# A change to a kernel

A Trainium2 kernel in raw Bass for eight cores. Each change is traced through the code before it is run; then its result is given, and at the end why.

## The inputs

From the reference program:

~~~python
D_MODEL = 1024
BATCH = 8
SEQ = 2048
DEPTH = 2
DEC_BATCH = 128
DEC_SEQ = 8
PAST_LEN = 16384
D_MIX = D_MODEL
D_A = D_MIX // 2
A_HEADS = 8
A_HEAD_DIM = D_A // A_HEADS
CHUNK = 128
D_B = D_MIX // 4
CONV_B = 31
D_C = D_MIX - D_A - D_B
CONV_C = 3
D_IN = 2 * D_A + 2 * D_B + 3 * D_C
D_FF = 4 * D_MODEL
EPS = 1e-6
def setup_inputs(seed: int = 0) -> dict:
    key = jax.random.key(seed)
    ks = jax.random.split(key, 24)
    nrm = lambda k, shp, sc: jax.random.normal(k, shp, jnp.float32) * sc
    return {
        "x_prompt": nrm(ks[0], (BATCH, SEQ, D_MODEL), 1.0),
        "x_sample": nrm(ks[1], (DEC_BATCH, DEC_SEQ, D_MODEL), 1.0),
        "state_conv_b": nrm(ks[2], (DEPTH, DEC_BATCH, CONV_B - 1, D_B), 0.5),
        "state_conv_c": nrm(ks[3], (DEPTH, DEC_BATCH, CONV_C - 1, D_C), 0.5),
        "norm1_g": 1.0 + nrm(ks[4], (DEPTH, D_MODEL), 0.02),
        "w_in": nrm(ks[5], (DEPTH, D_MODEL, D_IN), D_MODEL ** -0.5),
        "a_ln_g": 1.0 + nrm(ks[6], (DEPTH, D_A), 0.02),
        "a_ln_b": nrm(ks[7], (DEPTH, D_A), 0.02),
        "a_ws": nrm(ks[8], (DEPTH, A_HEADS, CHUNK, CHUNK), CHUNK ** -0.5),
        "a_bias": 1.0 + nrm(ks[9], (DEPTH, A_HEADS, CHUNK), 0.02),
        "b_conv_w": nrm(ks[10], (DEPTH, CONV_B, D_B), CONV_B ** -0.5),
        "b_conv_b": nrm(ks[11], (DEPTH, D_B), 0.02),
        "b_ln_g": 1.0 + nrm(ks[12], (DEPTH, D_B), 0.02),
        "b_ln_b": nrm(ks[13], (DEPTH, D_B), 0.02),
        "c_conv_w": nrm(ks[14], (DEPTH, CONV_C, D_C), CONV_C ** -0.5),
        "w_out": nrm(ks[15], (DEPTH, D_MIX, D_MODEL), D_MIX ** -0.5),
        "norm2_g": 1.0 + nrm(ks[16], (DEPTH, D_MODEL), 0.02),
        "w_ff1": nrm(ks[17], (DEPTH, D_MODEL, D_FF), D_MODEL ** -0.5),
        "w_ff2": nrm(ks[18], (DEPTH, D_FF, D_MODEL), D_FF ** -0.5),
        "norm_f_g": 1.0 + nrm(ks[19], (D_MODEL,), 0.02),
    }
~~~

## The kernel

This version passes the check below. Parts that the changes do not touch are left out, as marked.

~~~python
import numpy as np
from contextlib import ExitStack
import concourse.bass as bass
import concourse.mybir as mybir
from concourse.bass_utils import run_bass_kernel_spmd
F32 = mybir.dt.float32
BF16 = mybir.dt.bfloat16
AF = mybir.ActivationFunctionType
ALU = mybir.AluOpType
D = 1024
DA = 512
DB = 256
# ... lines 13 to 23 left out
PIECES = [(0, 0, 2), (0, 2, 4), (0, 6, 6), (0, 12, 5), (1, 0, 6), (1, 6, 6), (1, 12, 5)]
# ... lines 25 to 27 left out
NTF = [p[2] for p in PIECES]
NBLK = 4
POS = ["A3", "A4", "N2", "A5", "A6", "A7", "A8", "A9", "B", "N1", "A1", "A2", "K", "C1", "C2", "D"]
WEIGHT = [2, 2, 2, 2, 2, 2, 2, 2, 2, 2, 2, 2, 4, 4, 3, 2]
WINDOW = [((1, "A6"), (3, "A8")), ((3, "A9"), (6, "A8")), ((6, "A9"), (9, "A8")), ((9, "A9"), (12, "A8")), ((12, "A9"), (15, "A8")),
          ((15, "A9"), (18, "N2"))]
WCOL = [(1280, 256), (1024, 256), (1792, 256), (2048, 256), (512, 512), (0, 512), (1536, 256)]
def ly(m):
    return m // 9
def isamp(m):
    return m % 9 == 8
def nt(m):
    return 1 if isamp(m) else 2
# ... lines 41 to 47 left out
    return 0 if m == 0 else 2 * m - 1
def qn2(m):
    return 2 * m + 2 if m < NM - 1 else 2 * NM - 1
NSEQ = [nt(0)] + [n for m in range(NM) for n in ([nt(m + 1)] if m + 1 < NM else []) + [nt(m)]]
def NC(q):
# ... lines 53 to 61 stand in the diff
    return sum(2 * NBLK * NTF[i] for i in range(k))
def unit1(k, b, i):
    ng = len(groups1(k))
    if b == 0:
        j, uh = i // 8, i // 4 % 2
# ... lines 67 to 76 left out
def slotuse(t, k):
    return sum(1 for i in range(k + 1) if t < NTF[i])
# ... lines 79 to 82 left out
def piece_of(l, t):
    for k in range(NK):
        if FLY[k] == l and FT0[k] <= t < FT0[k] + NTF[k]:
# ... lines 86 to 88 left out
def last_group(k):
    return group_of(FLY[k], FT0[k] + NTF[k] - 1)
# ... lines 91 to 95 left out
def early_tiles(k, j):
    t0, n = groups1(k)[j]
    cut = tile0(last_group(k)) - FT0[k]
    return t0, min(t0 + n, cut) - t0
# ... lines 100 to 103 left out
def f1_late(m):
    return any(u[0] < ending(m) and u[2] == 1 for u in units_at(m + 1, "N2"))
def kept(m):
    return sum(1 for i in range(m + 1) if ending(i) is None)
def finals(k, t):
    return sum(NTF[i] for i in range(k) if FLY[i] == L - 1) + t
def stage_units(k):
    u = []
    for b in range(NBLK):
        u += [(k, b, 1, i) for i in range(n1u(k))]
        u += [(k, b, 2, i) for i in range(2 * NTF[k])]
# ... lines 115 to 122 left out
        units = stage_units(k)
# ... lines 124 to 132 left out
def units_at(m, pos):
    return PLACE.get(m * len(POS) + POS.index(pos), [])
class Sems:
    pass
def build_nc():
# ... lines 138 to 145 left out
    norm1_g = din("norm1_g", [L, D])
    w_in = din("w_in", [L, D, DIN])
# ... lines 148 to 156 left out
    w_out = din("w_out", [L, D, D])
    norm2_g = din("norm2_g", [L, D])
    w_ff1 = din("w_ff1", [L, D, DFF])
    w_ff2 = din("w_ff2", [L, DFF, D])
    norm_f_g = din("norm_f_g", [D])
    y_o = dout("y", [T, D])
# ... lines 163 to 167 left out
    xm = [nc.dram_tensor("xm%d" % i, [T, D], F32).ap() for i in range(L)]
    xf = nc.dram_tensor("xf", [T, D], F32).ap()
    hd = [nc.dram_tensor("hd%d" % i, [17, 128, D], BF16).ap() for i in range(L)]
# ... lines 171 to 173 left out
    with ExitStack() as es:
# ... lines 175 to 179 left out
        Wout = sb("Wout", [128, 8, D], BF16)
        W = [sb("W%d" % i, [128, 8, 512], BF16) for i in range(4)]
        XF = sb("XF", [128, 6, D], F32)
        h2T = sb("h2T", [128, 6, 8, 128], BF16)
        aT = sb("aT", [128, 8, 768], BF16)
        XM = [sb("XM%d" % i, [128, 2, D], F32) for i in range(2)]
        xn = sb("xn", [128, 2, D], BF16)
        gb = [sb("gb%d" % i, [128, D], F32) for i in range(2)]
        hT = sb("hT", [128, 8, 256], BF16)
        uv = sb("uv", [128, 2, D], BF16)
        cat = sb("cat", [128, 8, 256], BF16)
        gv = sb("gv", [128, 2, DA], F32)
        G = sb("G", [128, 2, 286], F32)
        CX = sb("CX", [128, 2, 258], F32)
# ... lines 194 to 199 left out
        ident = sb("ident", [128, 128], F32)
# ... lines 201 to 204 left out
        gfb = sb("gfb", [128, D], F32)
        rlt = sb("rlt", [128, 3 * 384], BF16)
# ... lines 207 to 209 left out
        mhalf = sb("mhalf", [128, 2], F32)
        tab = sb("tab", [128, 1], F32)
        nst = sb("nst", [128, 2, 3, 2], F32)
        vst = sb("vst", [128, 2, 10], F32)
# ... lines 214 to 220 stand in the diff
        psb = [p[:].bitcast(BF16) for p in ps]
        uT = uv[:, 0, :].rearrange("p (c t) -> p c t", c=4)
        vn = uv[:, 1, :].rearrange("p (t c) -> p t c", t=2)
        h2s = uv[:].rearrange("p t (c n) -> p t c n", c=8)
# ... lines 225 to 256 left out
        def bank_sp(m, i):
            return (2 if m == 0 else 5) + i
        def bank_c1(m):
            return 0 if m == 0 else 7
        def bank_c2(m):
# ... lines 262 to 267 stand in the diff
            return ap.rearrange("p (q t) -> p q t", q=NQ)
        S = Sems()
        S.cst = sem("cst")
        S.wm = [sem("wm0"), sem("wm1")]
        S.bias = [sem("bias0"), sem("bias1")]
        S.win = [sem("win%d" % i) for i in range(7)]
        S.wout = sem("wout")
        S.w = [sem("w%d" % i) for i in range(4)]
        S.xml = [sem("xml0"), sem("xml1")]
        S.lnl = sem("lnl")
        S.hst = sem("hst")
        S.gfl = sem("gfl")
        S.h2l = [sem("h2l0"), sem("h2l1")]
        S.gb = [sem("gb0"), sem("gb1")]
        S.xfl = [sem("xfl%d" % i) for i in range(6)]
        S.setl = sem("setl")
        S.xms = [sem("xms0"), sem("xms1")]
        S.hds = sem("hds")
        S.xfs = [sem("xfs%d" % i) for i in range(6)]
        S.spill = sem("spill")
        S.sto = sem("sto")
        S.stp = sem("stp")
        S.ovs = sem("ovs")
        S.consts = sem("consts")
        S.selm = sem("selm")
        S.tril = sem("tril")
        S.p_cst = sem("p_cst")
        S.d_cst = sem("d_cst")
        S.p_ws = sem("p_ws")
        S.a_ws = sem("a_ws")
        S.p_sel = sem("p_sel")
        S.a_sel = sem("a_sel")
        S.p_bd = sem("p_bd")
        S.d_bd = sem("d_bd")
        S.p_rs = sem("p_rs")
        S.d_bb = sem("d_bb")
        S.p_hl = sem("p_hl")
        S.a_hl = sem("a_hl")
        S.a_sq = sem("a_sq")
        S.o_ne = sem("o_ne")
        S.o_rs = sem("o_rs")
        S.d_xn = sem("d_xn")
        S.p_nt = sem("p_nt")
        S.a_nv = sem("a_nv")
        S.p_c = sem("p_c")
        S.p_g = sem("p_g")
        S.p_x = sem("p_x")
        S.p_a = sem("p_a")
        S.p_v = sem("p_v")
        S.p_u = sem("p_u")
        S.p_b = sem("p_b")
        S.p_sp = sem("p_sp")
        S.a_tcp = sem("a_tcp")
        S.a_th = sem("a_th")
        S.a_gv = sem("a_gv")
        S.a_u = sem("a_u")
        S.d_cxh = sem("d_cxh")
        S.d_cx = sem("d_cx")
        S.d_gh = sem("d_gh")
        S.d_g = sem("d_g")
        S.d_cc = sem("d_cc")
        S.d_yc = sem("d_yc")
        S.d_vs = sem("d_vs")
        S.o_vr = sem("o_vr")
        S.d_vn = sem("d_vn")
        S.d_vo = sem("d_vo")
        S.d_mix = sem("d_mix")
        S.d_ya = sem("d_ya")
        S.d_tap = sem("d_tap")
        S.p_ct = sem("p_ct")
        S.d_ys = sem("d_ys")
        S.o_yr = sem("o_yr")
        S.d_yt = sem("d_yt")
        S.p_yb = sem("p_yb")
        S.a_yb = sem("a_yb")
        S.p_wo = sem("p_wo")
        S.d_wo = sem("d_wo")
        S.a_sc = sem("a_sc")
        S.p_st = sem("p_st")
        S.a_st = sem("a_st")
        S.p_sp8 = sem("p_sp8")
        S.a_sp8 = sem("a_sp8")
        S.p_f1 = sem("p_f1")
        S.a_rl = sem("a_rl")
        S.a_f = sem("a_f")
        S.p_f2 = sem("p_f2")
        S.d_x = sem("d_x")
        S.a_zs = sem("a_zs")
        S.o_ze = sem("o_ze")
        S.o_zr = sem("o_zr")
        S.d_y = sem("d_y")
        NHL = 5
        NSS = 5
# ... lines 361 to 368 left out
        def sync_engine(sp):
            def load_x(m):
# ... lines 371 to 376 left out
                if m == 10:
                    sp.wait_ge(S.d_vo, 3)
                t0, n = tile0(m), nt(m)
# ... lines 380 to 388 left out
                if isamp(m):
                    sp.dma_start(out=XM[s][:, 1, 0:512], in_=a_ln_g[ly(m):ly(m) + 1, :].partition_broadcast(128)).then_inc(S.lnl, 16)
                    sp.dma_start(out=XM[s][:, 1, 512:1024], in_=a_ln_b[ly(m):ly(m) + 1, :].partition_broadcast(128)).then_inc(S.lnl, 16)
# ... lines 392 to 402 left out
            def store_x(m):
                s, t0, n = m % 2, tile0(m), nt(m)
# ... lines 405 to 407 left out
            def store_h(m):
                t0, n = tile0(m), nt(m)
# ... lines 410 to 412 left out
            def load_h2(k, j):
                t0, n = early_tiles(k, j)
                if n <= 0:
                    return
                sp.wait_ge(S.p_f1, b1(k))
                sp.wait_ge(S.hds, 16 * kept(group_of(FLY[k], FT0[k] + t0 + n - 1)))
                sp.dma_start(out=h2T[:, t0:t0 + n, :, :].rearrange("p t c n -> p t (c n)"),
                             in_=hd[FLY[k]][FT0[k] + t0:FT0[k] + t0 + n].rearrange("t p f -> p t f")).then_inc(S.h2l[j], 16)
# ... lines 421 to 433 left out
            def store_tile(k, t):
                r = (FT0[k] + t) * 128
                if FLY[k] < L - 1:
                    sp.wait_ge(S.d_x, b2(k) + 7 * NTF[k] + t + 1)
# ... lines 438 to 441 left out
            def units(us):
                for (k, b, kind, i) in us:
                    if kind == 1 and b == NBLK - 1 and i == n1u(k) - 1 and k + 1 < NK:
                        for j in range(len(groups1(k + 1))):
                            load_h2(k + 1, j)
                    if kind == 2 and b == NBLK - 1 and i >= NTF[k]:
                        store_tile(k, i - NTF[k])
                        if i == 2 * NTF[k] - 1 and k + 1 < NK:
                            load_xf(k + 1)
# ... lines 451 to 464 left out
            def store_prompt_states(l):
                sp.wait_ge(S.a_sp8, 2 * l + 1)
                sp.dma_start(out=ncbp_o[l, :, :], in_=xnf[0:30, 0:256]).then_inc(S.stp, 16)
                sp.wait_ge(S.a_sp8, 2 * l + 2)
                sp.dma_start(out=nccp_o[l, :, :], in_=xnf[0:2, 256:512]).then_inc(S.stp, 16)
            def store_states(l):
                n = NSS * l
# ... lines 472 to 498 left out
            for m in range(NM):
# ... lines 500 to 505 left out
                if m > 0:
                    if m + 1 < NM:
                        load_x(m + 1)
                    second_norm(m - 1)
# ... lines 510 to 522 stand in the diff
                if m == 8:
                    reload()
                if isamp(m):
                    store_prompt_states(ly(m))
                for pos in ("K", "C1", "C2"):
                    units(units_at(m, pos))
                if m > 0:
                    store_x(m)
                if isamp(m):
                    store_states(ly(m))
                units(units_at(m, "D"))
# ... lines 534 to 536 left out
            units(units_at(NM, "N2"))
# ... lines 538 to 540 left out
            sp.wait_ge(S.sto, 16 * NSS * L)
            sp.wait_ge(S.stp, 16 * 2 * L)
            sp.wait_ge(S.ovs, 16 * L)
        def tensor_engine(pe):
# ... lines 545 to 552 left out
            def a1(m):
                pe.wait_ge(S.win[0], 32 * (ly(m) + 1))
# ... lines 555 to 561 left out
            def a2(m):
                pe.wait_ge(S.win[1], 32 * (ly(m) + 1))
# ... lines 564 to 569 left out
            def a3(m):
                pe.wait_ge(S.win[2], 32 * (ly(m) + 1))
# ... lines 572 to 578 left out
            def a4(m):
                pe.wait_ge(S.win[3], 32 * (ly(m) + 1))
# ... lines 581 to 583 left out
            def av(m, tt):
                if tt == 0:
                    pe.wait_ge(S.win[4], 32 * (ly(m) + 1))
# ... lines 587 to 593 left out
            def au(m, j):
                if j == 0:
                    pe.wait_ge(S.win[5], 32 * (ly(m) + 1))
# ... lines 597 to 602 left out
            def a9(m):
                pe.wait_ge(S.win[6], 32 * (ly(m) + 1))
# ... lines 605 to 607 left out
            def spatial(m):
# ... lines 609 to 615 left out
                R = BD if isamp(m) else wsT
# ... lines 617 to 643 left out
            def n2(m):
# ... lines 645 to 650 left out
                if isamp(m):
                    pe.wait_ge(S.a_st, NSS * (ly(m) + 1))
                norm_t(qn2(m), NB2)
            def hist(m):
# ... lines 655 to 661 left out
                for c in range(2):
                    ins = pe.transpose(ps[4][:, c * 128:c * 128 + r], hst[0:r, c * 128:(c + 1) * 128], ident[0:r, 0:r])
                ins.then_inc(S.p_hl, 1)
            def prompt_states(m):
                l = ly(m)
                if m + 1 < NM:
                    pe.wait_ge(S.a_nv, NC(qn1(m + 1) + 1))
                pe.wait_ge(S.d_yc, m + 1)
# ... lines 670 to 678 stand in the diff
                if m == 0:
                    pe.wait_ge(S.d_bb, 8)
                elif m + 1 < NM:
                    pe.wait_ge(S.a_nv, NC(qn1(m + 1) + 1))
                else:
                    pe.wait_ge(S.a_u, 2 * NM)
                for tt in range(nt(m)):
                    for c in range(2):
                        ins = pe.transpose(ps[bank_c1(m)][:, tt * 256 + c * 128:tt * 256 + (c + 1) * 128], acc[:, c, tt * 128:(tt + 1) * 128], ident[:])
                    ins.then_inc(S.p_ct, 1)
            def c2(m):
# ... lines 690 to 695 left out
                if isamp(m):
                    pe.wait_ge(S.a_sp8, 2 * (ly(m) + 1))
                for c in range(2):
                    for tt in range(nt(m)):
                        ins = pe.transpose(ps[bank_c2(m)][:, c * n + tt * 128:c * n + (tt + 1) * 128], yt[:, tt, c * 128:(c + 1) * 128], ident[:])
                    ins.then_inc(S.p_yb, 1)
            def wo(m):
                pe.wait_ge(S.wout, 64 * (ly(m) + 1))
# ... lines 704 to 716 left out
            def states(m):
                n = NSS * ly(m)
                pe.wait_ge(S.a_sc, 4 * (ly(m) + 1))
# ... lines 720 to 722 left out
                for s4 in range(4):
                    if s4 >= 2:
                        pe.wait_ge(S.a_st, n + s4 - 1)
                    for c in range(2):
                        ins = pe.transpose(ps[6 + s4 % 2][0:120, c * 128:(c + 1) * 128], [tcp, th][c][:, s4 * 120:(s4 + 1) * 120], ident[:])
                    ins.then_inc(S.p_st, 1)
                pe.wait_ge(S.a_st, n + 3)
                for c in range(2):
                    ins = pe.transpose(ps[6][0:32, c * 128:(c + 1) * 128], [tcp, th][c][:, 480:512], ident[:])
                ins.then_inc(S.p_st, 1)
            def setup(l):
# ... lines 734 to 738 left out
                for hg in range(2):
                    for j in range(4):
                        ins = pe.transpose(ps[2 + hg][:, j * 128:(j + 1) * 128], Wm[l][:, hg * 4 + j, :], ident[:])
# ... lines 742 to 762 left out
            def f1(k, b, i):
                u = b1(k) + b * n1u(k) + i
                uh, j, hc = unit1(k, b, i)
                t0, n_t = groups1(k)[j]
# ... lines 767 to 773 left out
                if u >= 2:
                    pe.wait_ge(S.a_rl, u - 1)
# ... lines 776 to 782 left out
            def f2(k, b, i):
                u = b2(k) + b * 2 * NTF[k] + i
                half, t = i // NTF[k], i % NTF[k]
                if t == 0:
                    pe.wait_ge(S.w[2 + half], 32 * (k * NBLK + b + 1))
                pe.wait_ge(S.a_f, b1(k) + b * n1u(k) + squares_for(k, b, t))
# ... lines 789 to 792 left out
                for c in range(8):
                    ins = pe.matmul(ps[2 + u % 2][:], lhsT=aT[:, c, t * 128:(t + 1) * 128], rhs=W[2 + half][:, c, :], start=(c == 0),
                                    stop=(c == 7))
                ins.then_inc(S.p_f2, 1)
            def units(us):
                for (k, b, kind, i) in us:
                    if kind == 1:
                        f1(k, b, i)
                    else:
                        f2(k, b, i)
# ... lines 803 to 805 left out
            pe.transpose(ps[0][:, 0:128], cstA, ident[:]).then_inc(S.p_cst, 1)
            pe.transpose(ps[1][:, 0:NCST], cstB[0:NCST, :], ident[0:NCST, 0:NCST]).then_inc(S.p_cst, 1)
# ... lines 808 to 810 left out
            for m in range(NM):
# ... lines 812 to 821 left out
                units(units_at(m, "N2"))
                av(m, 0)
                units(units_at(m, "A5"))
                if nt(m) == 2:
                    av(m, 1)
                units(units_at(m, "A6"))
                au(m, 0)
                units(units_at(m, "A7"))
                au(m, 1)
                units(units_at(m, "A8"))
                a9(m)
                units(units_at(m, "A9"))
                spatial(m)
                units(units_at(m, "B"))
                if m + 1 < NM:
                    n1(m + 1)
                units(units_at(m, "N1"))
                if m + 1 < NM:
                    a1(m + 1)
                units(units_at(m, "A1"))
                if m + 1 < NM:
                    a2(m + 1)
                units(units_at(m, "A2"))
                hist(m)
                if isamp(m):
                    prompt_states(m)
                units(units_at(m, "K"))
                c1(m)
                units(units_at(m, "C1"))
# ... lines 851 to 859 stand in the diff
            units(units_at(NM, "N2"))
            units(stage_units(NK - 1))
        def scalar_engine(act):
            def norm_sq(m, q):
                if q > 0:
                    act.wait_ge(S.p_nt, NC(q))
                for tt in range(nt(m)):
                    if q == qn2(m):
                        act.wait_ge(S.d_wo, 2 * TI(m) + 2 * tt + 2)
                    ins = act.activation(out=xn[:, tt, :], in_=xmix(m, tt) if q == qn2(m) else XM[m % 2][:, tt, :], func=AF.Square, scale=1.0 / 32.0,
# ... lines 870 to 874 left out
            def n1v(m):
                if m > 0:
                    act.wait_ge(S.p_b, m)
                for tt in range(nt(m)):
                    act.wait_ge(S.p_nt, NC(qn1(m)) + tt + 1)
                    act.activation(out=hT[:, :, tt * 128:(tt + 1) * 128], in_=psb[[7, 4][tt]].rearrange("p (c n) -> p c n", c=8),
                                   func=AF.Copy).then_inc(S.a_nv, 1)
            def n2s(m):
                if isamp(m):
                    act.wait_ge(S.stp, 32 * (ly(m) + 1))
                norm_sq(m, qn2(m))
            def n2v(m):
# ... lines 887 to 890 left out
                elif k > 0:
                    act.wait_ge(S.p_f1, b1(k))
                for tt in range(nt(m)):
                    act.wait_ge(S.p_nt, NC(qn2(m)) + tt + 1)
                    dst = h2s[:, tt, :, :] if k is None else h2T[:, tile0(m) - FT0[k] + tt, :, :]
                    act.activation(out=dst, in_=psb[6 + tt].rearrange("p (c n) -> p c n", c=8), func=AF.Copy
# ... lines 897 to 903 left out
            def a3(m):
# ... lines 905 to 909 left out
                if m == 9:
                    act.wait_ge(S.p_st, NSS)
                act.activation(out=tcp[:, :n], in_=ps[4][:, :n], func=AF.Copy).then_inc(S.a_tcp, 1)
            def av(m, tt):
# ... lines 914 to 918 left out
                act.activation(out=gv[:, tt, :], in_=ps[4 + tt][:], func=AF.Gelu_apprx_tanh).then_inc(S.a_gv, 1)
# ... lines 920 to 926 left out
            def hist(m):
# ... lines 928 to 931 left out
                for c in range(2):
                    if i < 4:
                        act.activation(out=GS[:, c, i * 4:(i + 1) * 4, 0:30],
                                       in_=ps[4][:, c * 128:c * 128 + 120].rearrange("p (q t) -> p q t", q=4), func=AF.Copy,
                                       scale=2.0).then_inc(S.a_hl, 1)
                    else:
                        act.activation(out=CXS[:, c, :, 0:2], in_=q3(ps[4][:, c * 128:c * 128 + 32]), func=AF.Copy).then_inc(S.a_hl, 1)
            def c2(m):
# ... lines 940 to 942 left out
                if m == 9:
                    act.wait_ge(S.sto, 16 * NSS)
                act.activation(out=tab[:], in_=mhalf[:, 0:1], func=AF.Silu)
                act.wait_ge(S.p_yb, 2 * m + 2)
                for c in range(2):
                    act.activation(out=cat[:, 4 + c, :n], in_=ps[bank_c2(m)][:, c * n:(c + 1) * n], func=AF.Silu, scale=blg(ly(m), c),
                                   bias=blb(ly(m), c)).then_inc(S.a_yb, 1)
            def prompt_states(m):
                l = ly(m)
                act.wait_ge(S.p_nt, NC(qn1(min(m + 1, NM - 1)) + 1))
# ... lines 953 to 961 stand in the diff
                act.wait_ge(S.p_wo, 2 * TI(m + 1))
# ... lines 963 to 968 stand in the diff
                                   ).then_inc(S.a_st, 1)
                act.wait_ge(S.p_st, n + 5)
                act.activation(out=hst[0:32, :], in_=ps[6][0:32, 0:256], func=AF.Copy).then_inc(S.a_st, 1)
            def setup(l):
                for hg in range(2):
                    act.wait_ge(S.p_ws, 2 * l + hg + 1)
                    act.activation(out=WSL[l][:, hg * 4:(hg + 1) * 4, :], in_=ps[2 + hg][:].rearrange("p (c t) -> p c t", c=4),
                                   func=AF.Copy).then_inc(S.a_ws, 1)
                for hg in range(2):
                    act.wait_ge(S.p_sel, 2 * l + hg + 1)
                    if l > 0:
                        act.wait_ge(S.p_bd, 2 * l)
                    act.activation(out=tmx[hg], in_=ps[hg][0:8, :], func=AF.Copy).then_inc(S.a_sel, 1)
            def f1(k, b, i):
                u = b1(k) + b * n1u(k) + i
# ... lines 984 to 993 stand in the diff
                    square(k, b, i)
            def square(k, b, i):
                u = b1(k) + b * n1u(k) + i
                uh, j, hc = unit1(k, b, i)
                t0, n_t = groups1(k)[j]
                if uh == 0 and hc == 0 and k + b > 0:
# ... lines 1000 to 1006 stand in the diff
                act.wait_ge(S.a_f, b1(k + 1))
                if z >= 1:
                    act.wait_ge(S.a_zs, z)
                if z >= 2:
                    act.wait_ge(S.o_zr, z - 1)
                act.activation(out=junk[:], in_=XF[:, t, :], func=AF.Square, scale=1.0 / 32.0, accum_out=fst[:, z % 2, 0:1]
                               ).then_inc(S.a_zs, 1)
            def units(us):
                for (k, b, kind, i) in us:
                    if kind == 1:
                        f1(k, b, i)
                    elif FLY[k] == L - 1 and b == NBLK - 1 and i >= NTF[k]:
                        final_sq(k, i - NTF[k])
# ... lines 1020 to 1022 left out
            for m in range(NM):
# ... lines 1024 to 1033 left out
                units(units_at(m, "N2"))
# ... lines 1035 to 1037 left out
                units(units_at(m, "A5"))
                if nt(m) == 2:
                    av(m, 1)
                units(units_at(m, "A6"))
                au(m, 0)
                units(units_at(m, "A7"))
# ... lines 1044 to 1046 left out
                units(units_at(m, "A8"))
                units(units_at(m, "A9"))
                units(units_at(m, "B"))
                if m + 1 < NM:
                    n1v(m + 1)
                units(units_at(m, "N1"))
                if m + 1 < NM:
                    a2(m + 1)
                units(units_at(m, "A1"))
                units(units_at(m, "A2"))
                hist(m)
                if isamp(m):
                    prompt_states(m)
                units(units_at(m, "K"))
                units(units_at(m, "C1"))
                c2(m)
                units(units_at(m, "C2"))
# ... lines 1064 to 1069 stand in the diff
            n2v(NM - 1)
            units(units_at(NM, "N2"))
            units(stage_units(NK - 1))
        def vector_engine(dve):
            taps = [0]
            def tap(m):
                l = ly(m)
# ... lines 1077 to 1079 left out
                if isamp(m):
# ... lines 1081 to 1083 left out
                if i == 0:
                    dve.wait_ge(S.d_g, m + 1)
                    if isamp(m):
# ... lines 1087 to 1091 left out
                if k == 0:
                    ins = dve.tensor_scalar(out=dst, in0=src, scalar1=bcw(l, 0, c), scalar2=bcb(l, c), op0=ALU.mult, op1=ALU.add)
                else:
                    dve.wait_ge(S.d_tap, taps[0] - 1)
                    ins = dve.scalar_tensor_tensor(out=dst, in0=src, scalar=bcw(l, k, c), in1=dst, op0=ALU.mult, op1=ALU.add)
# ... lines 1097 to 1101 left out
            def norm_x(m, q, i):
                dve.wait_ge(S.o_rs, q + 1)
                dve.wait_ge(S.gb[i], 16 * (ly(m) + 1))
                for tt in range(nt(m)):
                    dve.scalar_tensor_tensor(out=xn[:, tt, :], in0=xmix(m, tt) if i == 1 else XM[m % 2][:, tt, :], scalar=nst[:, q % 2, 2, tt:tt + 1], in1=gb[i][:],
                                             op0=ALU.mult, op1=ALU.mult).then_inc(S.d_xn, 1)
            def cx(m):
                n = 128 * nt(m)
                if isamp(m):
                    pass
                elif m % 9 == 0:
                    dve.memset(CX[:, :, 0:2], 0.0).then_inc(S.d_cxh, 1)
                else:
                    dve.wait_ge(S.d_cx, m)
                    dve.tensor_copy(out=CX[:, :, 0:2], in_=CX[:, :, 256:258]).then_inc(S.d_cxh, 1)
                dve.wait_ge(S.p_x, m + 1)
                dve.wait_ge(S.a_tcp, m + 1)
                if isamp(m):
                    for c in range(2):
                        ins = dve.tensor_tensor(out=CXS[:, c, :, 2:10], in0=q3(ps[5][:, c * n:(c + 1) * n]),
                                                in1=q3(tcp[:, c * n:(c + 1) * n]), op=ALU.mult)
                else:
                    if m == 9:
                        dve.wait_ge(S.p_sp8, 2)
                    dve.wait_ge(S.d_cxh, halos(m))
                    ins = dve.tensor_tensor(out=CX[:, :, 2:258], in0=ps[5][:].rearrange("p (c t) -> p c t", c=2),
                                            in1=tcp[:].rearrange("p (c t) -> p c t", c=2), op=ALU.mult)
                ins.then_inc(S.d_cx, 1)
            def glu(m):
                n = 128 * nt(m)
                if isamp(m):
# ... lines 1133 to 1140 left out
                if isamp(m):
                    for c in range(2):
                        ins = dve.scalar_tensor_tensor(out=GS[:, c, :, 30:38], in0=q3(th[:, c * n:(c + 1) * n]), scalar=1.0,
                                                       in1=q3(ps[6][:, c * n:(c + 1) * n]), op0=ALU.add, op1=ALU.mult)
                else:
                    if m == 9:
                        dve.wait_ge(S.p_sp8, 2)
                    dve.wait_ge(S.d_gh, halos(m))
                    ins = dve.scalar_tensor_tensor(out=G[:, :, 30:286], in0=th[:].rearrange("p (c t) -> p c t", c=2), scalar=1.0,
                                                   in1=ps[6][:].rearrange("p (c t) -> p c t", c=2), op0=ALU.add, op1=ALU.mult)
                ins.then_inc(S.d_g, 1)
            def vstat(m, tt):
                v = TI(m) + tt
                dve.wait_ge(S.a_gv, v + 1)
                dve.bn_stats(out=vst[:, tt, 0:6], in_=gv[:, tt, :]).then_inc(S.d_vs, 1)
                dve.wait_ge(S.d_vs, 3 * v + 1)
                dve.bn_aggr(out=vst[:, tt, 6:8], in_=vst[:, tt, 0:6]).then_inc(S.d_vs, 1)
                dve.wait_ge(S.d_vs, 3 * v + 2)
                dve.tensor_scalar(out=vst[:, tt, 8:9], in0=vst[:, tt, 7:8], scalar1=EPS, scalar2=None, op0=ALU.add).then_inc(S.d_vs, 1)
            def convc(m, k):
                l = ly(m)
                n = 128 * nt(m)
                if k == 0:
                    dve.wait_ge(S.d_cx, m + 1)
                    if isamp(m):
# ... lines 1166 to 1169 left out
                    if m == 9:
                        dve.wait_ge(S.p_st, NSS)
                for c in range(2):
                    i = 6 * m + 2 * k + c
                    if isamp(m):
                        src, dst = CXS[:, c, :, k:k + 8], q3(accC[:, c, :n])
                    else:
                        src, dst = CX[:, c, k:k + n], accC[:, c, :n]
                    if k == 0:
                        ins = dve.tensor_scalar(out=dst, in0=src, scalar1=ccw(l, 0, c), scalar2=None, op0=ALU.mult)
                    else:
                        dve.wait_ge(S.d_cc, i - 1)
                        ins = dve.scalar_tensor_tensor(out=dst, in0=src, scalar=ccw(l, k, c), in1=dst, op0=ALU.mult, op1=ALU.add)
                    ins.then_inc(S.d_cc, 1)
            def vnorm(m):
                for tt in range(nt(m)):
                    v = TI(m) + tt
                    if tt == 0:
                        dve.wait_ge(S.o_vr, m + 1)
                        if m > 0:
# ... lines 1190 to 1205 stand in the diff
                dve.wait_ge(S.d_cc, 6 * (m + 1))
                if m > 0:
                    dve.wait_ge(S.p_wo, 2 * TI(m))
                if m == 9:
                    dve.wait_ge(S.sto, 16 * NSS)
                dve.tensor_tensor(out=cat[:, 6:8, :n], in0=ps[4][:, 0:2 * n].rearrange("p (c t) -> p c t", c=2), in1=accC[:, :, :n],
                                  op=ALU.mult).then_inc(S.d_yc, 1)
            def ya(m, i):
                l = ly(m)
# ... lines 1215 to 1223 left out
                for blk in (2 * i, 2 * i + 1):
                    o = (blk % 2) * 256
                    if isamp(m):
# ... lines 1227 to 1231 left out
                    dve.scalar_tensor_tensor(out=z, in0=z, scalar=lng(l, blk), in1=bs, op0=ALU.mult, op1=ALU.add).then_inc(S.d_mix, 1)
                dve.wait_ge(S.d_mix, 4 * m + 2 * i + 2)
                dve.tensor_tensor(out=cat[:, 2 * i:2 * i + 2, :n], in0=p[:].rearrange("p (c t) -> p c t", c=2)[:, :, :n],
                                  in1=uT[:, 2 * i:2 * i + 2, :n], op=ALU.mult).then_inc(S.d_ya, 1)
            def ystat(m):
# ... lines 1237 to 1244 left out
                dve.tensor_scalar(out=yst[:, 0:n, 8], in0=yst[:, 0:n, 7], scalar1=EPS, scalar2=None, op0=ALU.add).then_inc(S.d_ys, 1)
            def ynorm(m):
                dve.wait_ge(S.o_yr, m + 1)
                dve.wait_ge(S.d_cx, m + 1)
                for tt in range(nt(m)):
                    dve.tensor_scalar(out=yt[:, tt, :], in0=ps[bank_c1(m)][:, tt * 256:(tt + 1) * 256], scalar1=yst[:, tt, 6:7],
                                      scalar2=yst[:, tt, 9:10], op0=ALU.subtract, op1=ALU.mult).then_inc(S.d_yt, 1)
            def wo(m):
                if m == 0:
                    dve.wait_ge(S.p_sel, 4)
                for tt in range(nt(m)):
                    for half in range(2):
# ... lines 1257 to 1259 left out
                        dve.tensor_tensor(out=xmix(m, tt)[:, h], in0=ps[bank_wo(m, 2 * tt + half)][:], in1=XM[m % 2][:, tt, h], op=ALU.add
                                          ).then_inc(S.d_wo, 1)
            def setup(l):
                for hg in range(2):
                    dve.wait_ge(S.p_bd, 2 * l + hg + 1)
                    dve.tensor_tensor(out=BDL[l][:, hg * 4:(hg + 1) * 4, :], in0=ps[2 + hg][:].rearrange("p (c t) -> p c t", c=4),
                                      in1=Msk.unsqueeze(1).broadcast_to([128, 4, 128]), op=ALU.mult).then_inc(S.d_bd, 1)
                dve.wait_ge(S.p_rs, l + 1)
                dve.wait_ge(S.bias[l], 128)
                for blk in range(4):
                    dve.scalar_tensor_tensor(out=BBL[l][:, blk, :], in0=ps[0][:, blk * 128:(blk + 1) * 128], scalar=lnb(l, blk),
                                             in1=BBL[l][:, blk, :], op0=ALU.mult, op1=ALU.add).then_inc(S.d_bb, 1)
            def f2(k, b, i):
                u = b2(k) + b * 2 * NTF[k] + i
                half, t = i // NTF[k], i % NTF[k]
# ... lines 1275 to 1280 left out
                if b > 0:
                    dve.wait_ge(S.d_x, u - 2 * NTF[k] + 1)
                x = XF[:, t, half * 512:(half + 1) * 512]
                dve.tensor_tensor(out=x, in0=ps[2 + u % 2][:], in1=x, op=ALU.add).then_inc(S.d_x, 1)
            def final(k, t):
# ... lines 1286 to 1288 left out
                dve.scalar_tensor_tensor(out=XF[:, t, :], in0=XF[:, t, :], scalar=fst[:, z % 2, 2:3], in1=gfb[:], op0=ALU.mult,
                                         op1=ALU.mult).then_inc(S.d_y, 1)
            def units(us, m, fill=4):
                for (k, b, kind, i) in us:
                    if kind == 2:
                        f2(k, b, i)
                        if FLY[k] == L - 1 and b == NBLK - 1:
                            if i > NTF[k]:
                                final(k, i - NTF[k] - 1)
                            if i == 2 * NTF[k] - 1:
                                final(k, NTF[k] - 1)
                    if m is not None:
                        some_taps(m, 3 if kind == 1 else 1)
                if m is not None and not us:
                    some_taps(m, fill)
            TAPS = dict(C1=4, C2=8, D=12, A3=16, A4=20, N2=24, A5=28, A6=33, A7=38, A8=43, A9=46, N1=48, A1=53, A2=58)
            def even(m, pos):
                if m is not None and m < 3:
                    some_taps(m, max(0, TAPS[pos] + 62 * m - taps[0]))
# ... lines 1308 to 1335 left out
            dve.tensor_scalar(out=cA[:, 0:124], in0=ps[0][:, 0:124], scalar1=0.5, scalar2=None, op0=ALU.mult).then_inc(S.d_cst, 1)
# ... lines 1337 to 1341 left out
            for m in range(NM):
# ... lines 1343 to 1346 left out
                even(m, "A3")
# ... lines 1348 to 1350 left out
                even(m, "A4")
                convc(m, 0)
                units(units_at(m, "N2"), m, 9)
                even(m, "N2")
                vstat(m, 0)
                units(units_at(m, "A5"), m)
                even(m, "A5")
                if nt(m) == 2:
                    vstat(m, 1)
                units(units_at(m, "A6"), m)
                even(m, "A6")
                convc(m, 1)
                units(units_at(m, "A7"), m)
                even(m, "A7")
                vnorm(m)
                convc(m, 2)
                units(units_at(m, "A8"), m)
                even(m, "A8")
                yc(m)
                units(units_at(m, "A9"), m)
                even(m, "A9")
                if m + 1 < NM:
                    norm_x(m + 1, qn1(m + 1), 0)
                units(units_at(m, "B"), None if m + 1 < NM else m)
                ya(m, 0)
# ... lines 1376 to 1384 stand in the diff
                if m + 1 < NM:
                    glu(m + 1)
                ystat(m)
                at_c1 = units_at(m, "C1")
                if m + 1 < NM:
# ... lines 1390 to 1395 left out
                even(nx, "C1")
                units(units_at(m, "C2"), nx, 9)
                even(nx, "C2")
                wo(m)
                units(units_at(m, "D"), nx, 9)
                even(nx, "D")
# ... lines 1402 to 1404 left out
            units(units_at(NM, "N2"), None)
            units(stage_units(NK - 1), None)
        def gpsimd_engine(pool):
# ... lines 1408 to 1418 left out
            def load_w(B, j):
                if B >= NK * NBLK:
                    return
                k, b = B // NBLK, B % NBLK
# ... lines 1423 to 1430 left out
            def norm(q, n):
                pool.wait_ge(S.a_sq, q + 1)
                s = nst[:, q % 2]
                pool.tensor_scalar(out=s[:, 1, 0:n], in0=s[:, 0, 0:n], scalar1=EPS, scalar2=None, op0=ALU.add).then_inc(S.o_ne, 1)
                pool.wait_ge(S.o_ne, q + 1)
                pool.tensor_tensor(out=s[:, 2, 0:n], in0=s[:, 1, 0:n], in1=mhalf[:, 0:n], op=ALU.pow).then_inc(S.o_rs, 1)
            def vpow(m):
                n = nt(m)
                pool.wait_ge(S.d_vs, 3 * TI(m + 1))
                pool.tensor_tensor(out=vst[:, 0:n, 9], in0=vst[:, 0:n, 8], in1=mhalf[:, 0:n], op=ALU.pow).then_inc(S.o_vr, 1)
# ... lines 1441 to 1444 left out
            def final(k, t):
# ... lines 1446 to 1450 left out
                pool.tensor_scalar(out=s[:, 1:2], in0=s[:, 0:1], scalar1=EPS, scalar2=None, op0=ALU.add).then_inc(S.o_ze, 1)
                pool.wait_ge(S.o_ze, z + 1)
                pool.tensor_tensor(out=s[:, 2:3], in0=s[:, 1:2], in1=mhalf[:, 0:1], op=ALU.pow).then_inc(S.o_zr, 1)
            def units(us):
                for (k, b, kind, i) in us:
                    B = k * NBLK + b
                    if kind == 1 and last_use(k, b, i):
                        pool.wait_ge(S.p_f1, b1(k) + b * n1u(k) + i + 1)
                        load_w(B + 1, unit1(k, b, i)[0])
                    if kind == 2 and i % NTF[k] == NTF[k] - 1:
                        pool.wait_ge(S.p_f2, b2(k) + b * 2 * NTF[k] + i + 1)
                        load_w(B + 1, 2 + i // NTF[k])
                    if kind == 2 and FLY[k] == L - 1 and b == NBLK - 1 and i >= NTF[k]:
                        final(k, i - NTF[k])
# ... lines 1465 to 1469 left out
            pool.memset(ident[:], 0.0).then_inc(S.consts, 1)
# ... lines 1471 to 1476 left out
            pool.tensor_copy(out=ident_bf[:], in_=ident[:]).then_inc(S.consts, 1)
# ... lines 1478 to 1572 left out
~~~

## The check

Each version is built for the chip and then run in the instruction-level simulator with its race detector on. The run must end, and the outputs must be finite and agree with the reference within bounds. A version can fail by a data race, a semaphore race, a deadlock, NaN or inf, wrong values, a read of memory that it has not written, or a refusal by the build. The simulator fills memory that was never written with NaN and refuses most reads of bytes that still belong to an earlier tile.

## Change 1, to the kernel above

~~~diff
--- before.py
+++ after.py
@@ -53,9 +53,11 @@
     return sum(NSEQ[:q])
 def groups1(k):
     n = NTF[k]
-    return [(0, n)] if n <= 2 else [(0, (n + 1) // 2), ((n + 1) // 2, n // 2)]
+    return [(0, n)] if n in (2, 4) else [(0, (n + 1) // 2), ((n + 1) // 2, n // 2)]
 def n1u(k):
     return 8 * len(groups1(k))
+def rl_depth(k):
+    return (2, 512) if NTF[k] == 4 else (3, 384)
 def b1(k):
     return sum(NBLK * n1u(i) for i in range(k))
 def b2(k):
@@ -214,7 +216,6 @@
         yst = sb("yst", [128, 2, 10], F32)
         fst = sb("fst", [128, 2, 3], F32)
         ps = [es.enter_context(nc.psum_tensor("ps%d" % i, [128, 512], F32)) for i in range(8)]
-        rl = [rlt[:, i * 384:(i + 1) * 384] for i in range(3)]
         junk = rlt[:, 0:D]
         accC = th[:].rearrange("p (c t) -> p c t", c=2)
         xnf = xn[:].rearrange("p t d -> p (t d)").bitcast(F32)
@@ -262,6 +263,9 @@
             return 1 if m == 0 else 4
         def bank_wo(m, i):
             return i if m == 0 else 4 + i
+        def rl(k, u):
+            n, w = rl_depth(k)
+            return rlt[:, u % n * w:(u % n + 1) * w]
         def xmix(m, tt):
             return XF[:, tt, :] if m == 0 else XM[m % 2][:, tt, :]
         def q3(ap):
@@ -510,13 +514,12 @@
                 if m == 9:
                     sp.wait_ge(S.d_xn, NC(qn2(8) + 1))
                     load_gb(1, 1)
-                for pos in ("N2", "A5", "A6", "A7", "A8"):
+                for pos in ("N2", "A5", "A6", "A7", "A8", "A9", "B", "N1", "A1"):
                     units(units_at(m, pos))
                 if isamp(m):
                     sp.wait_ge(S.d_vo, 3 * (ly(m) + 1))
                     sp.dma_start(out=vs_o[ly(m), :, :], in_=gv[:, 1, :]).then_inc(S.ovs, 16)
-                for pos in ("A9", "B", "N1", "A1", "A2"):
-                    units(units_at(m, pos))
+                units(units_at(m, "A2"))
                 if m == 0:
                     spill()
                     sp.dma_start(out=gfb[:], in_=norm_f_g.unsqueeze(0).partition_broadcast(128)).then_inc(S.gfl, 16)
@@ -670,9 +673,8 @@
                 for c in range(2):
                     ins = pe.transpose(ps[4][0:30, c * 128:(c + 1) * 128], G[:, c, 256:286], ident[:])
                 ins.then_inc(S.p_sp8, 1)
-                pe.wait_ge(S.a_sp8, 2 * l + 1)
                 for c in range(2):
-                    ins = pe.transpose(ps[4][0:2, c * 128:(c + 1) * 128], CX[:, c, 256:258], ident[:])
+                    ins = pe.transpose(ps[4][0:2, 256 + c * 128:384 + c * 128], CX[:, c, 256:258], ident[:])
                 ins.then_inc(S.p_sp8, 1)
             def c1(m):
                 pe.wait_ge(S.d_tap, 62 * (m + 1))
@@ -851,9 +853,9 @@
                 c2(m)
                 units(units_at(m, "C2"))
                 wo(m)
+                units(units_at(m, "D"))
                 if isamp(m):
                     states(m)
-                units(units_at(m, "D"))
             units(units_at(NM, "A3"))
             units(units_at(NM, "A4"))
             n2(NM - 1)
@@ -953,9 +955,8 @@
                 act.wait_ge(S.p_sp8, 2 * l + 1)
                 act.activation(out=xnf[0:30, 0:256], in_=ps[4][0:30, 0:256], func=AF.Copy, scale=0.5).then_inc(S.a_sp8, 1)
                 act.wait_ge(S.p_sp8, 2 * l + 2)
-                act.activation(out=xnf[0:2, 256:512], in_=ps[4][0:2, 0:256], func=AF.Copy).then_inc(S.a_sp8, 1)
+                act.activation(out=xnf[0:2, 256:512], in_=ps[4][0:2, 256:512], func=AF.Copy).then_inc(S.a_sp8, 1)
             def states(m):
-                n = NSS * ly(m)
                 act.wait_ge(S.p_yb, 2 * (m + 1))
                 act.wait_ge(S.d_g, min(m + 2, NM))
                 act.wait_ge(S.d_cx, m + 1)
@@ -963,6 +964,8 @@
                 for c in range(2):
                     act.activation(out=q3([tcp, th][c][:, 0:480]), in_=GS[:, c, :, 8:38], func=AF.Copy).then_inc(S.a_sc, 1)
                     act.activation(out=q3([tcp, th][c][:, 480:512]), in_=CXS[:, c, :, 8:10], func=AF.Copy).then_inc(S.a_sc, 1)
+            def states_out(m):
+                n = NSS * ly(m)
                 for s4 in range(4):
                     act.wait_ge(S.p_st, n + s4 + 1)
                     act.activation(out=so[0:120, s4, :], in_=ps[6 + s4 % 2][0:120, 0:256], func=AF.Copy, scale=0.5
@@ -984,10 +987,10 @@
                 n = 128 * groups1(k)[unit1(k, b, i)[1]][1]
                 act.wait_ge(S.p_f1, u + 1)
                 if u >= 3:
-                    act.wait_ge(S.a_f, u - 2)
+                    act.wait_ge(S.a_f, max(u - rl_depth(k)[0] + 1, b1(k)))
                 if b == 0 and i < 3 and finals(k, 0) > 0:
                     act.wait_ge(S.a_zs, finals(k, 0))
-                act.activation(out=rl[u % 3][:, :n], in_=ps[u % 2][:, :n], func=AF.Relu).then_inc(S.a_rl, 1)
+                act.activation(out=rl(k, u)[:, :n], in_=ps[u % 2][:, :n], func=AF.Relu).then_inc(S.a_rl, 1)
                 if i > 0:
                     square(k, b, i - 1)
                 if i == n1u(k) - 1:
@@ -1000,7 +1003,7 @@
                     pk, pb = (k, b - 1) if b > 0 else (k - 1, NBLK - 1)
                     act.wait_ge(S.p_f2, b2(pk) + (pb * 2 + 1) * NTF[pk] + min(t0 + n_t, NTF[pk]))
                 act.wait_ge(S.a_rl, u + 1)
-                act.activation(out=aT[:, hc, t0 * 128:(t0 + n_t) * 128], in_=rl[u % 3][:, :128 * n_t], func=AF.Square).then_inc(S.a_f, 1)
+                act.activation(out=aT[:, hc, t0 * 128:(t0 + n_t) * 128], in_=rl(k, u)[:, :128 * n_t], func=AF.Square).then_inc(S.a_f, 1)
             def final_sq(k, t):
                 z = finals(k, t)
                 act.wait_ge(S.d_x, b2(k) + 7 * NTF[k] + t + 1)
@@ -1064,6 +1067,8 @@
                 if isamp(m):
                     states(m)
                 units(units_at(m, "D"))
+                if isamp(m):
+                    states_out(m)
                 n2s(m)
             units(units_at(NM, "A3"))
             units(units_at(NM, "A4"))
@@ -1190,16 +1195,16 @@
                             h2s_read(dve, m - 1)
                     dve.tensor_scalar(out=vn[:, tt, :], in0=gv[:, tt, :], scalar1=vst[:, tt, 6:7], scalar2=vst[:, tt, 9:10],
                                       op0=ALU.subtract, op1=ALU.mult).then_inc(S.d_vn, 1)
-                if isamp(m):
-                    l = ly(m)
-                    x = XM[m % 2][:, 1, :]
-                    dve.tensor_scalar(out=gv[:, 1, :], in0=gv[:, 0, :], scalar1=vst[:, 0, 6:7], scalar2=vst[:, 0, 9:10],
-                                      op0=ALU.subtract, op1=ALU.mult).then_inc(S.d_vo, 1)
-                    dve.wait_ge(S.lnl, 32 * (l + 1))
-                    dve.wait_ge(S.d_vo, 3 * l + 1)
-                    dve.tensor_tensor(out=gv[:, 1, :], in0=gv[:, 1, :], in1=x[:, 0:512], op=ALU.mult).then_inc(S.d_vo, 1)
-                    dve.wait_ge(S.d_vo, 3 * l + 2)
-                    dve.tensor_tensor(out=gv[:, 1, :], in0=gv[:, 1, :], in1=x[:, 512:1024], op=ALU.add).then_inc(S.d_vo, 1)
+            def vout(m):
+                l = ly(m)
+                x = XM[m % 2][:, 1, :]
+                dve.tensor_scalar(out=gv[:, 1, :], in0=gv[:, 0, :], scalar1=vst[:, 0, 6:7], scalar2=vst[:, 0, 9:10],
+                                  op0=ALU.subtract, op1=ALU.mult).then_inc(S.d_vo, 1)
+                dve.wait_ge(S.lnl, 32 * (l + 1))
+                dve.wait_ge(S.d_vo, 3 * l + 1)
+                dve.tensor_tensor(out=gv[:, 1, :], in0=gv[:, 1, :], in1=x[:, 0:512], op=ALU.mult).then_inc(S.d_vo, 1)
+                dve.wait_ge(S.d_vo, 3 * l + 2)
+                dve.tensor_tensor(out=gv[:, 1, :], in0=gv[:, 1, :], in1=x[:, 512:1024], op=ALU.add).then_inc(S.d_vo, 1)
             def yc(m):
                 n = 128 * nt(m)
                 dve.wait_ge(S.p_b, m + 1)
@@ -1376,9 +1381,12 @@
                 units(units_at(m, "N1"), m, 0)
                 even(m, "N1")
                 ya(m, 1)
-                for pos in ("A1", "A2"):
-                    units(units_at(m, pos), m)
-                    even(m, pos)
+                units(units_at(m, "A1"), m)
+                even(m, "A1")
+                if isamp(m):
+                    vout(m)
+                units(units_at(m, "A2"), m)
+                even(m, "A2")
                 units(units_at(m, "K"), m)
                 some_taps(m, 62)
                 nx = m + 1 if m + 1 < NM else None
~~~

### Trace

1. The diff, hunk by hunk.
 - `groups1`: a piece of 4 tiles (k=1 only) becomes one group (0, 4). `rl_depth` is new.
 - `rl` changes from a fixed list to `rl(k, u)`, a view into `rlt`.
 - Sync: the `vs_o` store and its `S.d_vo` wait move from after A8 to after A1.
 - PE `prompt_states`: the wait on `S.a_sp8` goes, and the CX transposes move to `ps[4]` columns 256 to 511.
 - PE: `states` moves behind the D units.
 - ACT `prompt_states`: the second copy reads columns 256 to 511.
 - ACT: `states` is split, with `states_out` after the D units.
 - ACT `f1`/`square`: new `S.a_f` bound and the `rl` call.
 - DVE: the `gv[:, 1]` computation moves from `vnorm` to `vout`, after A1.

2. Sizes for k=1. `n1u(1)` = 8, `b1(1)` = 32, `b1(2)` = 64. One unit is 512 columns. `ps[u % 2][:, :n]` with n = 512 fp32 fills exactly one 2 KiB bank, the limit the Trainium skill's PSUM page gives for one matmul output. `rlt` has 1152 bf16 columns, so two slots of 512 end at 1024. Both fit.

3. Can a slot of `rl` be overwritten before its square has read it? The wait is `max(u - rl_depth(k)[0] + 1, b1(k))`.
 - u=32: max(31, 32) = 32, so every square of piece 0 is done before the slot layout changes from 384 to 512.
 - u=33: 32, slot 1, first use in this layout.
 - u=34: 33, so square 32 is done, the previous user of slot 0. It was issued in `f1` of u=33 by `square(k, b, i - 1)`.
 - u=64: max(62, 64) = 64, the change back to three slots. The last square of a block is issued at `if i == n1u(k) - 1`, so 64 is reachable.
 - Pieces 4 to 6 keep depth 3. `junk` still waits for `S.a_f` at `b1(k + 1)`.
 This closes.

4. Is h2T complete for the merged group? `early_tiles(1, 0)`: the last group of piece 1 is m=2, cut = 4 - 2 = 2, so tiles 0 and 1 come from `hd` and tiles 2 and 3 from `n2v(2)` at (3, "N2"). The window of piece 1 starts at (3, "A9"), which is later in program order. The waits in `f1` that name `S.h2l` and the late tiles are among lines 767 to 773, left out, so nothing is concluded from them. Only j=0 is loaded for k=1; j=1 had zero early tiles before (cut 2, t0 2), so the increments of `S.h2l[1]` do not change.

5. aT reuse. For k=1, b=0 `square` waits for `p_f2` at 0 + 7*2 + min(4, 2) = 16, all of piece 0. For b=1 it is `b2(1)` + 4 + 4, all of block 0. PE issues those f2 units before block 1's f1 units, and DVE drains them from banks 2 and 3 in the same order. No cycle is found.

6. `vout` reads `gv[:, 0, :]` and `vst` later than before. Can `av(9, 0)` overwrite `gv[:, 0]` first? The second operation waits `S.d_vo` at 3l+1, so the read is complete before DVE goes on to `ynorm(8)`, which raises `S.d_yt`. ACT passes `act.wait_ge(S.p_yb, 2 * m + 2)` in `c2(8)` before `av(9, 0)`; those transposes read `yt`, which `ynorm(8)` writes. PE's wait for `yt` is in lines 690 to 695, left out, but the change does not touch it. `vst` columns 0 to 8 are rewritten by DVE's own `vstat(9)`, and column 9 by GpSimd's `vpow(9)`, which first waits `S.d_vs` for `vstat(9)`. `XM[0][:, 1]` is protected by `if m == 10: sp.wait_ge(S.d_vo, 3)`. The wait that orders the `vs_o` DMA against `av(9, 1)` would lie in lines 914 to 918, left out.

7. Does Sync now stall in a cycle at `S.d_vo`? It waits after A1 for DVE's `vout`, also after A1. `S.lnl` was loaded by `load_x(8)` at m=7. Sync's later work, the A2 units, is not needed by any printed line before DVE's `vout`. What `reload()` feeds is left out. No cycle is shown.

8. `states`: ACT copies into `tcp`/`th` (`S.a_sc`), runs the D units, then `states_out`. PE runs the D units, then the transposes. For s4=2 PE waits `S.a_st` at n+1, which `states_out` gives after `p_st` at n+1. D units use banks 0 to 3, the transposes 6 and 7. `convc(9)` and `a3(9)` still wait `S.p_st` at `NSS`. `store_states` in Sync precedes Sync's D units. Could ACT's D units need a load that Sync issues at D? Windows change piece between A8 and A9, so no first f1 of a new piece shares D with its own `load_h2`. This closes.

9. `prompt_states` at m=8, l=0. PE issues two transposes into `ps[4][0:30, 0:256]`, the last with `S.p_sp8` +1, giving 1. Formerly PE then stopped at `pe.wait_ge(S.a_sp8, 2 * l + 1)`. Now it goes straight to `ps[4][0:2, 256 + c * 128:384 + c * 128]`, the last raising `S.p_sp8` to 2.
 ACT waits `S.p_sp8` at 1 and reads `ps[4][0:30, 0:256]`. It waits for 2 only before its second copy. Is there any other edge from the CX transposes to the first copy? ACT's earlier wait is on `S.p_nt`, raised by an earlier norm transpose. In the other direction, PE's waits at the top are `S.a_nv` and `S.d_yc`, both before the G transposes. None orders the two.

10. Do disjoint columns save it? Columns 0 to 255 and 256 to 511 of fp32 are bytes 0 to 1023 and 1024 to 2047 of one 2 KiB bank. Partitions 0 to 29 and 0 to 1 are both in quadrant 0. The Trainium skill's PSUM page states that a TensorE write and a ScalarE read in the same bank and quadrant collide even at disjoint columns, with an error and wrong data for the reader. The removed wait was therefore guarding the bank as well as the reused columns. In `c2` ACT by contrast waits `2 * m + 2`, for both halves of the bank, before its first read. The same open pair recurs at m=17 with counts 3 and 4.

11. Rest of that hunk: `c2` on PE waits `S.a_sp8` at 2(l+1), so both copies end before bank 4 is rewritten, and `cx(9)`/`glu(9)` wait `S.p_sp8` at 2. The values would be right if no collision happened.

12. Weighing: steps 2 to 8 show no failure on printed lines. Step 9 leaves a PE write and an ACT read of bank 4, quadrant 0, without any order, first met at m=8. It is a PSUM bank conflict, which the check counts as a data race. The remaining doubt is whether the detector reports it when the bytes differ and the accesses do not happen to overlap in time. The forecast is a data race.

Verdict before the run: it fails with a data race (chance of passing: 21 in 100).

### Result

The version failed with a data race.

~~~text
PsumBankConflict: PSUM bank conflict (core 0): Activation READ(ps4) and the earlier PE WRITE(ps4) both use PSUM bank 4, partitions 0-31, and nothing orders them: the earlier instruction is PE instruction #3592 and engine Activation is only synchronized with PE instructions through #3590.
Prior Instruction I-4350 :  PE Matmult out=[dt.float32@ps4_set+384:[[512, 2], [1, 128]]] in=[dt.float32@ident_set:[[128, 128], [1, 128]], dt.float32@CX_set+514:[[516, 128], [1, 2]]] start_tensor_calc=True stop_tensor_calc=True is_transpose=True tile_size=(128, 32) tile_position=(0, 0)  update:S[p_sp8]++1
Current Instruction I-12004 : ACT Activation out=[dt.float32@xn_set:[[1024, 30], [1, 256]]] in=[dt.float32@ps4_set:[[512, 30], [1, 256]], 0, 0.5, 0] func=ActivationFunctionType.Copy  update:S[a_sp8]++1
~~~

## Trying a fix

Step 9 found this fault. PE #3592 is the c=1 CX transpose (offset 384 = 256 + 128), #3590 the last G transpose that ACT's wait at 2 * l + 1 covers. The first copy must wait for 2 * l + 2, which leaves PE's removed stop removed.

~~~diff
--- before.py
+++ after.py
@@ -953,7 +953,6 @@
                 l = ly(m)
                 act.wait_ge(S.p_nt, NC(qn1(min(m + 1, NM - 1)) + 1))
-                act.wait_ge(S.p_sp8, 2 * l + 1)
+                act.wait_ge(S.p_sp8, 2 * l + 2)
                 act.activation(out=xnf[0:30, 0:256], in_=ps[4][0:30, 0:256], func=AF.Copy, scale=0.5).then_inc(S.a_sp8, 1)
-                act.wait_ge(S.p_sp8, 2 * l + 2)
                 act.activation(out=xnf[0:2, 256:512], in_=ps[4][0:2, 256:512], func=AF.Copy).then_inc(S.a_sp8, 1)
             def states(m):
~~~

The wait at 2 for m=8 and at 4 for m=17 puts both copies behind all four transposes, and c2 on PE still waits for both copies before later transposes. PE waits for nothing from ACT between its two increments, so no cycle arises, and no memory is added. What remains is a second fault hidden by the first: the merged group's left-out waits, the later vout, or the split states. The printed lines show none, so a pass is likely. Chance of passing: 80 in 100.

The patched version passed the check.

The run confirms that the bank conflict is gone and that no second fault shows in the simulator; the patched version was not run on a chip. The patch cures the fault. It gives up the overlap of ACT's first copy with the CX transposes, and it keeps two parts of the change: the wait stays removed from the tensor engine, and the results stay in disjoint columns. The same lines serve m=8 and m=17. The change's other hunks were not tested alone.

## Why change 1 failed

The deciding rule, which the Trainium skill's PSUM page states, is that two engines must be ordered per bank and quadrant, not per address. Before the change `pe.wait_ge(S.a_sp8, 2 * l + 1)` kept the CX transposes behind ACT's copy of the G rows. A chip would be harmed too if the accesses overlap: the page reports status 1004 and mostly wrong data for the reader.

The trace in hindsight. Steps 9 and 10 decided it, and both hold: step 9 found the removed wait and the missing edge, and step 10 showed that disjoint columns still share bank and quadrant. The result settles step 12's doubt whether the detector reports accesses with different bytes. Steps 4, 6 and 7 left h2T loading, the order of the `vs_o` DMA against `av(9, 1)` and `reload()` on left-out lines. The patched version keeps those edits and passes, so the simulator has no objection to them; the chip remains untested there.

To carry over. When a change puts two results into disjoint columns of one PSUM bank and drops the wait between them, check every tensor-engine write to that bank and quadrant, not only those to the columns that are read. Each must either be covered by a wait of the reading engine before its read, or itself wait until that read has ended.
